# A change to a kernel

A Trainium2 kernel in raw Bass. Each change is traced through the code before it is run; then its result is given, and at the end why.

## The inputs

From the reference program:

~~~python
D_MODEL = 1024
BATCH = 1
SEQ = 1024
DEPTH = 1
N_BRANCH = 4
BW = 256
EPS = 1e-6
RWKV_HEADS = 4
RWKV_HEAD = BW // RWKV_HEADS
RWKV_DECAY_LORA = 64
RWKV_A_LORA = 64
RWKV_SHIFT_WIDTH = 3 * BW + RWKV_DECAY_LORA + RWKV_A_LORA
RWKV_LN_EPS = 64e-5
HGRN_HEADS = 4
HGRN_EXPAND = BW // HGRN_HEADS
HGRN_VHEAD = BW // HGRN_HEADS
HGRN_CHUNK = 64
RET_HEADS = 4
RET_VHEAD = BW // RET_HEADS
RET_QKHEAD = RET_VHEAD // 2
RET_QK = RET_HEADS * RET_QKHEAD
RET_CHUNK = 128
ROPE_BASE = 10000.0
LRU_BLOCKS = 4
LRU_BLOCK = BW // LRU_BLOCKS
CONV_WIDTH = 4
LRU_C = 8.0
IN_SPLITS = (
    BW, BW, BW, RWKV_DECAY_LORA, RWKV_A_LORA, BW,
    BW, BW, BW, BW,
    RET_QK, RET_QK, BW, BW,
    BW, BW,
    N_BRANCH * D_MODEL,
)
IN_WIDTH = sum(IN_SPLITS)
kernel_name = "hybrid_rwkv7_hgrn2_retnet_rglru_trunk"
~~~

The reference program's inputs, by name, type and shape:

~~~text
x: float32 [1, 1024, 1024]
c: float32 [1, 1024]
norm_g: float32 [1, 1024]
w_mod: float32 [1, 1024, 3072]
b_mod: float32 [1, 3072]
w_in: float32 [1, 1024, 7552]
rwkv_mu: float32 [1, 896]
rwkv_w0: float32 [1, 256]
rwkv_w2: float32 [1, 64, 256]
rwkv_a0: float32 [1, 256]
rwkv_a2: float32 [1, 64, 256]
rwkv_kk: float32 [1, 256]
rwkv_ka: float32 [1, 256]
rwkv_rk: float32 [1, 256]
rwkv_ln_g: float32 [1, 256]
rwkv_ln_b: float32 [1, 256]
hgrn_lb: float32 [1, 256]
hgrn_norm_g: float32 [1, 256]
ret_norm_g: float32 [1, 256]
lru_conv_w: float32 [1, 4, 256]
lru_conv_b: float32 [1, 256]
lru_wa: float32 [1, 4, 64, 64]
lru_ba: float32 [1, 256]
lru_wx: float32 [1, 4, 64, 64]
lru_bx: float32 [1, 256]
lru_lam: float32 [1, 256]
w_branch: float32 [1, 4, 256, 1024]
w_out: float32 [1, 1024, 1024]
final_g: float32 [1024]
~~~

## The kernel

This version passes the check below. Parts that the changes do not touch are left out, as marked.

~~~python
from contextlib import ExitStack
import numpy as np
import concourse.bass as bass
from concourse import mybir
F32 = mybir.dt.float32
F32R = mybir.dt.float32r
ACT = mybir.ActivationFunctionType
ALU = mybir.AluOpType
P = 128
T = 1024
D = 1024
BW = 256
KT = D // P
HALF = 512
NT = T // P
C = 64
RET_SCALE = 32 ** -0.5
EPS = 1e-6
RWKV_LN_EPS = 64e-5
LEVELS = (64, 32, 16, 8, 4, 2, 1)
NLOW = 6
AR, AK, AV, AWA, AG = 0, 2, 4, 6, 7
BQ, BF, BI, BG = 9, 11, 13, 15
CQ, CK, CV, CG = 17, 18, 19, 21
DX, DG = 23, 25
MG = 27
PARAMS = (("c", 8), ("norm_g", 8), ("b_mod", 16), ("mu", 7), ("w0", 2), ("a0", 2), ("kk", 2), ("ka", 2),
          ("rk", 2), ("ln_g", 2), ("ln_b", 2), ("lb", 2), ("hgrn_g", 2), ("ret_g", 2), ("conv_w", 8),
          ("conv_b", 2), ("ba", 2), ("bx", 2), ("lam", 2), ("eps", 1), ("ln_eps", 1), ("gamma_c", 1))
TABLES = (("ident", 128), ("blockones", 128), ("perm", 128), ("xi", 128), ("zeta", 128), ("decay", 512),
          ("low", NLOW * 32), ("m_rwkv", 128), ("lev", 6 * 64), ("up1", 64), ("eye64", 64), ("ret_head", 4))
def columns(fields):
    at, n = {}, 0
    for name, k in fields:
        at[name] = (n, n + k)
        n += k
    return at, n
PCOL, NPAR = columns(PARAMS)
TCOL, NTAB = columns(TABLES)
PROJ = {DX: 0, DX + 1: 1, DG: 2, DG + 1: 3, AR: 8, AR + 1: 9, AK: 10, AK + 1: 11, AV: 12, AV + 1: 13, AWA: 16,
        CQ: 20, CK: 21, CG: 6, CG + 1: 7, CV: 6, CV + 1: 7, BI: 10, BI + 1: 11, BQ: 0, BQ + 1: 1, AG: 2, AG + 1: 3, BG: 10, BG + 1: 11}
TIME_MAJOR = {CV: (22, 0), CV + 1: (22, 1), BI: (8, 0), BI + 1: (8, 1)}
GATED = (DG, DG + 1, CG, CG + 1, AG, AG + 1, BG, BG + 1)
BULK_D = [DX, DX + 1, DG, DG + 1]
BULK_A = [AR, AR + 1, AK, AK + 1, AV, AV + 1, AWA]
BULK_C = [CQ, CK, CV, CV + 1, CG, CG + 1]
BULK_B = [BF, BF + 1, AG, AG + 1, BI, BI + 1, BQ, BQ + 1, BG, BG + 1]
MERGE_BRANCHES = (3, 2, 0, 1)
MERGE_TILES = [(b, m) for b in MERGE_BRANCHES for m in (4, 5, 6, 7, 2, 3, 0, 1)]
BULK = (BULK_D + BULK_A + BULK_C + [MG + 8 * b + m for b, m in MERGE_TILES[:16]] + BULK_B
        + [MG + 8 * b + m for b, m in MERGE_TILES[16:]])
BULK_AT = {ct: n for n, ct in enumerate(BULK)}
Y_SLOT = {3: 2, 2: 6, 0: 2, 1: 10}
MERGED = 16
def build(nc, ins, out_d):
    x_d, w_mod_d, w_in_d, w_branch_d, w_out_d = (ins[n] for n in ("x", "w_mod", "w_in", "w_branch", "w_out"))
    with ExitStack() as ctx:
        def sb(name, shape, dt=F32):
            return ctx.enter_context(nc.sbuf_tensor(name, shape, dt))
        def sem(name):
            return ctx.enter_context(nc.semaphore(name))
        counts = {}
        def after(s):
            counts[s.name] = counts.get(s.name, 0) + 1
            return counts[s.name]
# ... lines 66 to 102 left out
        s_squares = sem("squares")
# ... lines 104 to 108 left out
        s_kz_tm_ready = sem("kz_tm_ready")
        s_ret_r_ready = sem("ret_r_ready")
        s_ret_q_ready = sem("ret_q_ready")
        s_ret_p_ready = sem("ret_p_ready")
# ... lines 113 to 142 left out
        s_b_z_ready = sem("b_z_ready")
        s_b_o_ready = sem("b_o_ready")
        s_b_s_ready = sem("b_s_ready")
        s_b_p_ready = sem("b_p_ready")
        s_b_scores_done = sem("b_scores_done")
        s_b_o_done = sem("b_o_done")
# ... lines 149 to 185 left out
        s_b_k_sig = sem("b_k_sig")
        s_b_gate_landed = sem("b_gate_landed")
        s_xr_landed = [sem(f"xr_landed{i}") for i in range(4)]
        s_final_g_landed = sem("final_g_landed")
# ... lines 190 to 195 left out
        s_vector_step = sem("vector_step")
# ... lines 197 to 208 left out
        slots = sb("slots", [P, 24, T])
# ... lines 210 to 216 left out
        bank = [ctx.enter_context(nc.psum_tensor(f"bank{i}", [P, HALF], F32)) for i in range(8)]
        def slot(i):
            return slots[:, i, :]
        def pair(i):
            return slots[:, i:i + 2, :]
        def pc(name, j=0):
            a = PCOL[name][0] + j
            return par[:, a:a + 1]
        def pcs(name):
            a, b = PCOL[name]
            return par[:, a:b]
        def tb(name):
            a, b = TCOL[name]
            return tab[:, a:b]
        def st(a, n):
            return stage[:, a:a + n]
# ... lines 233 to 260 left out
        def m13(h):
            return m_all[:, h % 2, 0, h // 2, :]
        def m24(h):
            return m_all[:, h % 2, 1, h // 2, :]
        xx = st(3844, 512).rearrange("p (a h t) -> p a h t", a=2, h=4)
        G = st(4356, 128)
# ... lines 267 to 280 left out
        OUT_W = (12, 13, 14, 15, 8, 9, 0, 1)
        def over(name, at, dt=F32):
            return nc.alloc_sbuf_tensor_at(name, [P, T], dt, offset=at)[:, :]
# ... lines 284 to 297 left out
        def _(sp):
            sp.dma_start(par[:, :], ins["params"]).then_inc(s_params_landed, 16)
            for i in range(NT // 2):
                sp.dma_start(slot(MERGED + i), x_d[0, i * P:(i + 1) * P, :]).then_inc(s_x_landed[i], 16)
# ... lines 302 to 306 left out
            for i in range(NT // 2, NT):
                sp.dma_start(slot(MERGED + i), x_d[0, i * P:(i + 1) * P, :]).then_inc(s_x_landed[i], 16)
            merge = 0
            for bi, ct in enumerate(BULK):
                if bi == 1:
                    for src, dst in ((ins["tables"][:, P:], tab[:, P:]), (ins["wa2"], wa2[:, :]),
                                     (ins["reset64"], reset)):
                        sp.dma_start(dst, src).then_inc(s_tables_landed, 16)
                    sp.wait_ge(s_lru_w_zero, 1)
                    for g, name in enumerate(("lru_wa", "lru_wx")):
                        for q in range(4):
                            j, r = q // 2, slice(64 * (q % 2), 64 * (q % 2) + 64)
                            sp.dma_start(lru_w[r, 2 * g + j, r], ins[name][0, q, :, :]).then_inc(
                                s_lru_w_landed, 16)
                for p in range(2):
# ... lines 322 to 326 left out
                if ct >= MG:
                    b, m = MERGE_TILES[merge]
                    if merge >= 2:
                        sp.wait_ge(s_br_done, 2 * (merge - 1))
                    src = w_branch_d[0, b, :, m * P:(m + 1) * P]
                    sp.dma_start(w_branch[merge % 2][:, :, :], src.rearrange("(k p) c -> p k c", p=P)).then_inc(
                        s_w_branch_landed[merge % 2], 16)
                    merge += 1
        @block.gpsimd
        def _(pool):
            nc.gpsimd.memset(lru_w[:, :, :], 0.0).then_inc(s_lru_w_zero, 1)
            def split_out_w(k):
                pool.wait_ge(s_x_landed[k], 32)
                if k < 4:
                    pool.wait_ge(s_y_ready[1], 4)
                else:
                    pool.wait_ge(s_gate_acc, 8)
                nc.gpsimd.tensor_copy(out_w_hi[k], out_w_raw[k]).then_inc(s_pool_step, 1)
                pool.wait_ge(s_pool_step, after(s_pool_step))
                nc.gpsimd.tensor_tensor(out_w_lo[k], out_w_raw[k], out_w_hi[k].bitcast(F32), ALU.subtract).then_inc(s_out_w_ready, 1)
# ... lines 347 to 377 left out
        def _(pe):
            mm = pe.matmul
            state = {"bi": 0, "merge": 0, "piece": 0, "turned": 0, "after_merge": False}
            def project(count):
                for _ in range(count):
# ... lines 383 to 385 left out
                    if state["after_merge"]:
                        pe.wait_ge(s_merged, 2 * state["merge"])
                        pe.wait_ge(s_evac, 2 * bi)
                        state["after_merge"] = False
# ... lines 390 to 394 left out
            def turn_tile(ct):
                bi = BULK_AT[ct]
                for n in range(2):
                    pe.wait_ge(s_evac, 2 * bi + n + 1)
                    for i4 in range(4):
                        last = pe.transpose(bank[(0 if bi % 2 == 0 else 2) + n][:, i4 * P:(i4 + 1) * P],
                                            slot(PROJ[ct])[:, n * HALF + i4 * P:n * HALF + (i4 + 1) * P], ident)
                    last.then_inc(s_tm_turned, 1)
                state["turned"] += 1
# ... lines 404 to 427 left out
            def project_part(part):
                bi = state["bi"]
                if part == 0:
                    pe.wait_ge(s_evac, 2 * bi - 2)
                    if BULK[bi - 2] in TIME_MAJOR:
                        pe.wait_ge(s_tm_ready, 4)
                stream(bi, BULK[bi], (0, 1) if bi % 2 == 0 else (2, 3), (part,))
            def fill(count):
                for _ in range(count):
                    merge_piece(state["piece"] % 10)
                    state["piece"] += 1
            def merge_piece(piece):
                bi, mi = state["bi"], state["merge"]
                if piece < 8:
                    if piece == 0:
# ... lines 443 to 456 left out
                if n == 1:
                    state["merge"] += 1
                    state["after_merge"] = True
            pe.wait_ge(s_ident_landed, 16)
# ... lines 461 to 509 left out
            def head_sums(src, turn):
                for j in range(2):
                    pe.wait_ge(s_squares, 2 * turn + j + 1)
                    for n in range(2):
                        mm(bank[4 + 2 * j + n][:, :], blockones,
                           slot(src + j)[:, n * HALF:(n + 1) * HALF], start=True, stop=True).then_inc(s_head_sums, 1)
# ... lines 516 to 534 left out
            v_c = pair(22).rearrange("p a t -> p (a t)").rearrange("p (i c) -> p i c", i=NT)
            pe.wait_ge(s_kz_tm_ready, 2)
            pe.wait_ge(s_ret_r_ready, 1)
            def ret_scores(i):
                pe.wait_ge(s_ret_q_ready, i + 1)
                if i >= 2:
                    pe.wait_ge(s_ret_p_ready, i - 1)
                mm(bank[5 + i % 2][:, :], slot(21)[:, i * P:(i + 1) * P], ret_q[i % 2], start=True, stop=True).then_inc(s_ret_s_done, 1)
            ret_scores(0)
            for i in range(NT):
                ts = slice(i * P, (i + 1) * P)
                if i + 1 < NT:
                    ret_scores(i + 1)
                mm(bank[4][:, 0:256], kz_tm[:, i, :], v_c[:, i, :], start=True, stop=True).then_inc(s_ret_kv_done, 1)
                project_part(i % 4)
                pe.wait_ge(s_ret_p_ready, i + 1)
                if i:
                    pe.wait_ge(s_ret_o_ready, i)
                for j in range(2):
                    mm(bank[7][:, j * P:(j + 1) * P], ret_r[:, j * P:(j + 1) * P], slot(16)[:, ts], start=True,
                       stop=False, skip_group_check=True)
                    for h in (2 * j, 2 * j + 1):
                        last = mm(bank[7][64 * (h % 2):64 * (h % 2) + 64, j * P:(j + 1) * P],
                                  v_c[:, i, 64 * h:64 * h + 64], ret_p[i % 2][:, h, :], start=False, stop=True,
                                  skip_group_check=True)
                last.then_inc(s_ret_o_done, 1)
                if i + 1 < NT:
                    pe.wait_ge(s_ret_r_ready, i + 2)
            fill(2)
            head_sums(16, 1)
            fill(2)
            pe.wait_ge(s_roots, 8)
            def turn(o, src):
                return pe.transpose(o, src, ident)
            def rwkv_products(i):
                ts = slice(i * P, (i + 1) * P)
                if i:
                    pe.wait_ge(s_a_y_ready, 2 * i)
                    pe.wait_ge(s_a_g_ready, 4 * i)
                pe.wait_ge(s_a_ends_ready, i + 1)
                turn(bank[4][:, 0:128], slot(12)[:, ts])
                turn(bank[4][:, 128:256], slot(13)[:, ts])
                for j in range(2):
                    turn(bank[4][:, 256 + j * P:384 + j * P], a_r[:, 2 * j:2 * j + 2, 0, :])
                turn(bank[5][:, 0:128], b_end[:, 0:2, :]).then_inc(s_a_tm1_done, 1)
                turn(bank[5][:, 128:256], b_end[:, 2:4, :])
# ... lines 581 to 600 left out
            def each(f):
                for h in range(4):
                    for c in range(2):
                        last = f(h, slice(64 * c, 64 * c + 64), c)
                return last
# ... lines 606 to 689 left out
            for i in range(NT):
                ts = slice(i * P, (i + 1) * P)
                pe.wait_ge(s_b_z_ready, i + 1)
                if i:
                    pe.wait_ge(s_b_o_ready, i)
                    pe.wait_ge(s_b_s_ready, 2 * i + 1)
                    pe.wait_ge(s_b_p_ready, i)
# ... lines 697 to 721 left out
                pe.wait_ge(s_b_s_ready, 2 * i + 1)
                for h in range(4):
                    j, r = h // 2, slice(64 * (h % 2), 64 * (h % 2) + 64)
                    hc = slice(64 * h, 64 * h + 64)
                    def o(a, b):
                        return bank[7][r, j * P + a:j * P + b]
                    mm(o(0, 128), h_s[r, j * 64:j * 64 + 64], h_qe[r, j, :], start=True, stop=False,
                       skip_group_check=True)
                    last = mm(o(0, 128), v_b[:, i, hc], h_p[:, h, :], start=False, stop=True, skip_group_check=True)
                last.then_inc(s_b_o_done, 1)
                pe.wait_ge(s_b_ke_ready, i + 1)
                for h in range(4):
                    j, r = h // 2, slice(64 * (h % 2), 64 * (h % 2) + 64)
                    hc = slice(64 * h, 64 * h + 64)
                    last = mm(bank[6][r, 384 + j * 64:448 + j * 64], ke_tm[:, hc], v_b[:, i, hc], start=True, stop=True)
                last.then_inc(s_b_snew_done, 1)
                fill(6 if i + 1 < NT else 3)
            pe.wait_ge(s_b_s_ready, 17)
            pe.wait_ge(s_squares, 8)
            for n in range(2):
                for j in range(2):
                    mm(bank[4 + 2 * j + n][:, :], blockones, slot(12 + j)[:, n * HALF:(n + 1) * HALF],
                       start=True, stop=True).then_inc(s_head_sums, 1)
            fill(83)
            pe.wait_ge(s_gate_acc, 8)
            pe.wait_ge(s_roots, 16)
            pe.wait_ge(s_ones2_ready, 1)
            for n in range(2):
                mm(bank[4 + n][:, :], ones2, slot(3)[:, n * HALF:(n + 1) * HALF], start=True, stop=True).then_inc(s_gate_done, 1)
            pe.wait_ge(s_out_w_ready, KT)
            pe.wait_ge(s_gate_read, 2)
            for tt in range(NT):
                for n in range(2):
                    bk = bank[(2 * tt + n) % 8]
                    if tt >= 4:
                        pe.wait_ge(s_out_read, 2 * (tt - 4) + n + 1)
                    if n == 0:
                        pe.wait_ge(s_merged_lo_ready, tt + 1)
                    for k in range(KT):
                        for q, (m, w) in enumerate(((merged_hi, out_w_hi), (merged_lo, out_w_hi),
# ... lines 762 to 767 left out
        def _(act):
            act.dma_start(ident, ins["tables"][:, 0:P]).then_inc(s_ident_landed, 16)
            def halves(n):
                return slice(n * HALF, (n + 1) * HALF)
            act.wait_ge(s_params_landed, 16)
            nc.scalar.activation(cond, pcs("c"), ACT.Silu).then_inc(s_cond_ready, 1)
            act.wait_ge(s_cond_ready, after(s_cond_ready))
            def squares_of_x(n):
                for i in range(4 * n, 4 * n + 4):
                    act.wait_ge(s_x_landed[i], 16)
                    nc.scalar.activation(scratch, slot(MERGED + i), ACT.Square, accum_out=ssq[:, i:i + 1])\
                        .then_inc(s_x_squares, 1)
                    act.wait_ge(s_x_squares, after(s_x_squares))
                half = slice(4 * n, 4 * n + 4)
                nc.scalar.activation(rs[:, half], ssq[:, half], ACT.Sqrt, scale=1.0 / D, bias=pc("eps"))\
                    .then_inc(s_x_rms, 1)
                act.wait_ge(s_x_rms, after(s_x_rms))
            def normalise_x(n):
                act.wait_ge(s_rs_ready, n + 1)
                for i in range(4 * n, 4 * n + 4):
                    nc.scalar.activation(slot(MERGED + i), slot(MERGED + i), ACT.Copy, scale=rs[:, i:i + 1])\
                        .then_inc(s_xn_ready, 1)
                    act.wait_ge(s_xn_ready, after(s_xn_ready))
# ... lines 791 to 794 left out
            for u in range(16):
                n, k = u // 8, u % 8
                act.wait_ge(s_hn_f32_ready, u + 1)
                nc.scalar.activation(hn_hi[:, k, halves(n)], hn_f32[u % 4], ACT.Copy).then_inc(s_hn_hi_ready, 1)
                act.wait_ge(s_hn_hi_ready, after(s_hn_hi_ready))
            act.wait_ge(s_lam_abs, 1)
# ... lines 801 to 804 left out
            act.wait_ge(s_lb_exp, after(s_lb_exp))
            state = {"bi": 0, "merge": 0}
            def evac(count):
                for _ in range(count):
# ... lines 809 to 811 left out
                    for n in range(2):
                        act.wait_ge(s_proj_done, 2 * bi + n + 1)
                        src = bank[banks[n]][:, :]
                        if ct in (BF, BF + 1):
                            nc.scalar.activation(b_f_raw[ct - BF][:, halves(n)], src, ACT.Copy).then_inc(s_evac, 1)
                            act.wait_ge(s_evac, after(s_evac))
                        else:
                            nc.scalar.activation(slot(PROJ[ct])[:, halves(n)], src,
                                                 ACT.Silu if ct in GATED else ACT.Copy).then_inc(s_evac, 1)
                            act.wait_ge(s_evac, after(s_evac))
                    state["bi"] += 1
            def evac_turned(ct, turned):
                bi = BULK_AT[ct]
                s0, j = TIME_MAJOR[ct]
                dst = pair(s0).rearrange("p a t -> p (a t)").rearrange("p (i c) -> p i c", i=NT)
                for n in range(2):
                    act.wait_ge(s_tm_turned, 2 * turned + n + 1)
                    nc.scalar.activation(dst[:, 4 * n:4 * n + 4, j * P:(j + 1) * P],
                                         bank[(0 if bi % 2 == 0 else 2) + n][:, :].rearrange("p (i c) -> p i c", c=P),
                                         ACT.Copy).then_inc(s_tm_ready, 1)
                    act.wait_ge(s_tm_ready, after(s_tm_ready))
            def merge_gate():
                bi, mi = state["bi"], state["merge"]
                for n in range(2):
                    act.wait_ge(s_proj_done, 2 * bi + n + 1)
                    if mi:
                        act.wait_ge(s_merged, 2 * (mi - 1) + n + 1)
                    nc.scalar.activation(sig[n], bank[n][:, :], ACT.Sigmoid).then_inc(s_evac, 1)
                    act.wait_ge(s_evac, after(s_evac))
                state["bi"] += 1
                state["merge"] += 1
            act.wait_ge(s_mod_read, 2)
            evac(4)
            for j in range(2):
                for g, bias in enumerate(("ba", "bx")):
                    for n in range(2):
                        act.wait_ge(s_gates_done, 4 * j + 2 * g + n + 1)
                        dst = slot(j) if g == 0 else slot(14 + j)
                        nc.scalar.activation(dst[:, halves(n)], bank[4 + 2 * g + n][:, :], ACT.Sigmoid,
                                             bias=pc(bias, j)).then_inc(s_gates_ready, 1)
                        act.wait_ge(s_gates_ready, after(s_gates_ready))
# ... lines 853 to 868 left out
            for j in range(2):
                for g, bias in enumerate(("w0", "a0")):
                    for n in range(2):
                        act.wait_ge(s_gates_done, 8 + 4 * j + 2 * g + n + 1)
                        dst = slot(j) if g == 0 else slot(14 + j)
                        nc.scalar.activation(dst[:, halves(n)], bank[4 + 2 * g + n][:, :], ACT.Sigmoid,
                                             bias=pc(bias, j)).then_inc(s_gates_ready, 1)
                        act.wait_ge(s_gates_ready, after(s_gates_ready))
            for j in range(2):
                act.wait_ge(s_a_kk_ready, j + 1)
                nc.scalar.activation(slot(18 + j), slot(4 + j), ACT.Square).then_inc(s_squares, 1)
                act.wait_ge(s_squares, after(s_squares))
            act.dma_start(slot(16), ins["cos"]).then_inc(s_cos_landed, 16)
            act.dma_start(slot(17), ins["sin"]).then_inc(s_sin_landed, 16)
            evac(1)
            for j in range(2):
                for n in range(2):
                    act.wait_ge(s_head_sums, 2 * j + n + 1)
                    nc.scalar.activation(slot(18 + j)[:, halves(n)], bank[4 + 2 * j + n][:, :], ACT.Sqrt)\
                        .then_inc(s_roots, 1)
                    act.wait_ge(s_roots, after(s_roots))
# ... lines 890 to 899 left out
            for i in range(NT):
# ... lines 901 to 905 left out
                if i % 4 == 3:
                    evac(1)
            def squares(src, tmp):
                for j in range(2):
                    nc.scalar.activation(slot(tmp + j), slot(src + j), ACT.Square).then_inc(s_squares, 1)
                    act.wait_ge(s_squares, after(s_squares))
            def roots(tmp, turn, scale, eps):
                for j in range(2):
                    act.wait_ge(s_head_sums, 4 * turn + 2 * j + 2)
                    for n in range(2):
                        nc.scalar.activation(slot(tmp + j)[:, halves(n)], bank[4 + 2 * j + n][:, :],
                                             ACT.Sqrt, scale=scale, bias=pc(eps)).then_inc(s_roots, 1)
                        act.wait_ge(s_roots, after(s_roots))
            def decays(i):
# ... lines 920 to 932 left out
                act.wait_ge(s_a_e_ready, after(s_a_e_ready))
            squares(18, 16)
            decays(0)
            roots(16, 1, 1.0 / 64, "eps")
            for i in range(NT):
# ... lines 938 to 942 left out
                act.wait_ge(s_a_tm_ready, after(s_a_tm_ready))
                merge_gate()
                act.wait_ge(s_a_p_done, i + 1)
                nc.scalar.activation(p_sb, bank[4][:, 0:256], ACT.Copy).then_inc(s_a_p_ready, 1)
# ... lines 947 to 961 left out
                if i + 1 < NT:
                    decays(i + 1)
                merge_gate()
            act.wait_ge(s_a_y_ready, 16)
            act.wait_ge(s_a_g_ready, 32)
# ... lines 967 to 970 left out
            act.wait_ge(s_merged, 32)
            act.dma_start(st(4352, T), ins["reset128"]).then_inc(s_reset128_landed, 16)
            for j in range(2):
                act.wait_ge(s_b_f_ready, j + 1)
# ... lines 975 to 977 left out
            act.wait_ge(s_a_centred, 4)
            squares(4, 6)
            act.wait_ge(s_a_rk_ready, 2)
            evac(1)
# ... lines 982 to 991 left out
                act.wait_ge(s_a_bonus_read, 2 * j + 2)
                nc.scalar.activation(slot(12 + j), b_f_raw[j], ACT.Sigmoid, scale=-1.0).then_inc(s_b_k_sig, 1)
                act.wait_ge(s_b_k_sig, after(s_b_k_sig))
            evac(2)
            for i in range(NT):
                act.wait_ge(s_b_scores_done, 2 * i + 1)
                nc.scalar.activation(ke_tm, bank[6][:, 0:256], ACT.Copy).then_inc(s_b_ke_ready, 1)
                act.wait_ge(s_b_ke_ready, after(s_b_ke_ready))
                act.wait_ge(s_b_o_done, i + 1)
                nc.scalar.activation(pair(6)[:, :, i * P:(i + 1) * P],
                                     bank[7][:, 0:256].rearrange("p (j t) -> p j t", j=2), ACT.Copy)\
                    .then_inc(s_b_o_ready, 1)
                act.wait_ge(s_b_o_ready, after(s_b_o_ready))
                if i + 1 < NT:
                    act.wait_ge(s_b_d_ready, i + 2)
                    nc.scalar.activation(dz[:, :, :, :], dz[:, :, :, :], ACT.Exp).then_inc(s_b_e_ready, 1)
                    act.wait_ge(s_b_e_ready, after(s_b_e_ready))
                    merge_gate()
            squares(6, 12)
            merge_gate()
            for n in range(2):
                for j in range(2):
                    act.wait_ge(s_head_sums, 12 + 2 * n + j + 1)
                    nc.scalar.activation(slot(12 + j)[:, halves(n)], bank[4 + 2 * j + n][:, :], ACT.Sqrt,
                                         scale=1.0 / 64, bias=pc("eps")).then_inc(s_roots, 1)
                    act.wait_ge(s_roots, after(s_roots))
            act.wait_ge(s_y_ready[1], 4)
            act.dma_start(slot(2), ins["b_gate"].partition_broadcast(P)).then_inc(s_b_gate_landed, 16)
            for k in range(KT):
                if k >= 4:
                    act.wait_ge(s_gate_acc, k - 3)
                    merge_gate()
                act.dma_start(gate_w[k % 4], w_mod_d[0, k * P:(k + 1) * P, 2 * D:3 * D]).then_inc(
                    s_w_mod_landed[k % 4], 16)
                act.dma_start(out_w_raw[k], w_out_d[0, k * P:(k + 1) * P, :]).then_inc(s_x_landed[k], 16)
            for _ in range(4):
                merge_gate()
            act.dma_start(xr[0], x_d[0, 0:P, :]).then_inc(s_xr_landed[0], 16)
            act.dma_start(final_g, ins["final_g"].partition_broadcast(P)).then_inc(s_final_g_landed, 16)
            def split_merged(tt):
                if tt >= 2:
                    act.wait_ge(s_out_done, 2 * (tt - 1))
                nc.scalar.activation(merged_hi[tt % 2].rearrange("p (k t) -> p k t", t=P),
                                     slots[:, MERGED:MERGED + KT, tt * P:(tt + 1) * P], ACT.Copy)\
                    .then_inc(s_merged_hi_ready, 1)
                act.wait_ge(s_merged_hi_ready, after(s_merged_hi_ready))
            act.wait_ge(s_merged, 64)
            split_merged(0)
            split_merged(1)
            for i in range(1, 4):
                act.dma_start(xr[i], x_d[0, i * P:(i + 1) * P, :]).then_inc(s_xr_landed[i], 16)
            for tt in range(NT):
                if tt + 2 < NT:
                    split_merged(tt + 2)
                act.wait_ge(s_h_ready, 2 * tt + 2)
                nc.scalar.activation(fin_squares, xr[tt % 4], ACT.Square, accum_out=ssq2[:, tt:tt + 1])\
                    .then_inc(s_h_squares, 1)
                act.wait_ge(s_h_squares, after(s_h_squares))
# ... lines 1050 to 1061 left out
        def _(dve):
            def halves(n):
                return slice(n * HALF, (n + 1) * HALF)
            MUL, ADD, SUB, MAX = ALU.mult, ALU.add, ALU.subtract, ALU.max
# ... lines 1066 to 1107 left out
            for u in range(17):
# ... lines 1109 to 1117 left out
                if u % 2 == 1:
                    v = u - 1
                    dve.wait_ge(s_hn_hi_ready, v + 1)
                    o = (slice(None), v % 8, halves(v // 8))
                    nc.vector.tensor_tensor(hn_lo[o], hn_f32[v % 4], hn_hi[o].bitcast(F32), SUB)\
                        .then_inc(s_hn_even_ready, 1)
# ... lines 1124 to 1208 left out
            for j in range(2):
                nc.vector.tensor_scalar(slot(4 + j), slot(10 + j), pc("kk", j), None, MUL).then_inc(s_a_kk_ready, 1)
                dve.wait_ge(s_a_kk_ready, after(s_a_kk_ready))
            for j in range(2):
                dve.wait_ge(s_gates_ready, 8 + 4 * (j + 1))
                a, k, ld = slot(14 + j), slot(10 + j), slot(j)
                nc.vector.tensor_scalar(slot(22 + j), a, 1.0, pc("ka", j), SUB, MUL).then_inc(s_vector_step, 1)
                dve.wait_ge(s_vector_step, after(s_vector_step))
                nc.vector.scalar_tensor_tensor(out=k, in0=slot(22 + j), scalar=1.0, in1=k, op0=ADD, op1=MUL)\
                    .then_inc(s_vector_step, 1)
                dve.wait_ge(s_vector_step, after(s_vector_step))
                nc.vector.tensor_scalar(ld, ld, float(-np.exp(-0.5)), None, MUL).then_inc(s_vector_step, 1)
                dve.wait_ge(s_vector_step, after(s_vector_step))
                dve.wait_ge(s_tables_landed, TAB_DMAS)
                nc.vector.tensor_tensor_scan(slot(22 + j), reset, ld, 0.0, MUL, ADD).then_inc(s_vector_step, 1)
                dve.wait_ge(s_vector_step, after(s_vector_step))
                nc.vector.tensor_copy(ld, slot(22 + j)).then_inc(s_a_b_ready, 1)
                dve.wait_ge(s_a_b_ready, after(s_a_b_ready))
            for j in range(2):
                dve.wait_ge(s_roots, 2 * j + 2)
                n, kk, a = slot(18 + j), slot(4 + j), slot(14 + j)
                nc.vector.tensor_scalar(n, n, 1e-12, None, MAX).then_inc(s_vector_step, 1)
                dve.wait_ge(s_vector_step, after(s_vector_step))
                nc.vector.reciprocal(n, n).then_inc(s_vector_step, 1)
                dve.wait_ge(s_vector_step, after(s_vector_step))
                nc.vector.scalar_tensor_tensor(out=kk, in0=kk, scalar=-1.0, in1=n, op0=MUL, op1=MUL)\
                    .then_inc(s_vector_step, 1)
                dve.wait_ge(s_vector_step, after(s_vector_step))
                nc.vector.scalar_tensor_tensor(out=a, in0=kk, scalar=-1.0, in1=a, op0=MUL, op1=MUL)\
                    .then_inc(s_a_norms_used, 1)
                dve.wait_ge(s_a_norms_used, after(s_a_norms_used))
            dve.wait_ge(s_cos_landed, 16)
            dve.wait_ge(s_sin_landed, 16)
            for q in range(2):
                for n in range(2):
                    dve.wait_ge(s_rot_done, 2 * q + n + 1)
                    s = slot(20 + q)[:, halves(n)]
                    nc.vector.tensor_tensor(rope_tmp[n], bank[4 + 2 * q + n][:, :], slot(17)[:, halves(n)], MUL)\
                        .then_inc(s_vector_step, 1)
                    dve.wait_ge(s_vector_step, after(s_vector_step))
                    nc.vector.tensor_tensor(s, s, slot(16)[:, halves(n)], MUL).then_inc(s_vector_step, 1)
                    dve.wait_ge(s_vector_step, after(s_vector_step))
                    nc.vector.tensor_tensor(s, s, rope_tmp[n], ADD).then_inc(s_vector_step, 1)
                    dve.wait_ge(s_vector_step, after(s_vector_step))
            def by_chunk(ap):
                return ap.rearrange("p (i t) -> p i t", t=P)
            def over_chunks(name):
                return tb(name).unsqueeze(1).to_broadcast([P, NT, P])
# ... lines 1257 to 1261 left out
            dve.wait_ge(s_vector_step, after(s_vector_step))
            nc.vector.memset(ret_r, 0.0).then_inc(s_ret_r_ready, 1)
            dve.wait_ge(s_ret_r_ready, after(s_ret_r_ready))
            heads = tb("ret_head").unsqueeze(2)
            def ret_mask_q(i):
                q_all = slot(20)[:, i * P:(i + 1) * P].unsqueeze(1).to_broadcast([P, 4, P])
                if i >= 2:
                    dve.wait_ge(s_ret_s_done, i - 1)
                nc.vector.tensor_tensor(ret_q[i % 2], q_all, heads.to_broadcast([P, 4, P]), MUL)\
                    .then_inc(s_ret_q_ready, 1)
                dve.wait_ge(s_ret_q_ready, after(s_ret_q_ready))
            ret_mask_q(0)
            ret_mask_q(1)
            for i in range(NT):
                dve.wait_ge(s_ret_kv_done, i + 1)
                nc.vector.tensor_tensor(ret_kv.rearrange("p (h v) -> p h v", h=4),
                                        bank[4][:, 0:256].rearrange("p (h v) -> p h v", h=4),
                                        heads.to_broadcast([P, 4, C]), MUL).then_inc(s_vector_step, 1)
                dve.wait_ge(s_vector_step, after(s_vector_step))
                if i >= 2:
                    dve.wait_ge(s_ret_o_done, i - 1)
                dve.wait_ge(s_ret_s_done, i + 1)
                nc.vector.tensor_tensor(ret_p[i % 2].rearrange("p h t -> p (h t)"), bank[5 + i % 2][:, :],
                                        tb("decay"), MUL).then_inc(s_ret_p_ready, 1)
                dve.wait_ge(s_ret_p_ready, after(s_ret_p_ready))
                if i + 2 < NT:
                    ret_mask_q(i + 2)
                dve.wait_ge(s_ret_o_done, i + 1)
                nc.vector.scalar_tensor_tensor(out=ret_r, in0=ret_r, scalar=pc("gamma_c"), in1=ret_kv,
                                               op0=MUL, op1=ADD).then_inc(s_ret_r_ready, 1)
                dve.wait_ge(s_ret_r_ready, after(s_ret_r_ready))
            def normed(o, tmp, turn, gain, g, final):
                for j in range(2):
                    dve.wait_ge(s_roots, 4 * turn + 2 * j + 2)
                    nc.vector.reciprocal(slot(tmp + j), slot(tmp + j)).then_inc(s_vector_step, 1)
                    dve.wait_ge(s_vector_step, after(s_vector_step))
                    nc.vector.tensor_tensor(slot(o + j), slot(o + j), slot(tmp + j), MUL).then_inc(s_vector_step, 1)
                    dve.wait_ge(s_vector_step, after(s_vector_step))
                    nc.vector.scalar_tensor_tensor(out=slot(g + j), in0=slot(o + j), scalar=pc(gain, j),
                                                   in1=slot(g + j), op0=MUL, op1=MUL).then_inc(final, 1)
                    dve.wait_ge(final, after(final))
            nc.vector.memset(Ep[:, :, 0:1], 1.0).then_inc(s_a_starts_ready, 1)
            dve.wait_ge(s_a_starts_ready, after(s_a_starts_ready))
            state = {"merge": 0}
            def merge():
                mi = state["merge"]
                b, m = MERGE_TILES[mi]
                bi = BULK_AT[MG + 8 * b + m]
                for n in range(2):
                    dve.wait_ge(s_evac, 2 * bi + n + 1)
                    dve.wait_ge(s_br_done, 2 * mi + n + 1)
                    o = slot(MERGED + m)[:, halves(n)]
                    if mi == 4 and n == 0:
                        dve.wait_ge(s_y_ready[2], 2)
                    if mi < 8:
                        nc.vector.tensor_tensor(o, sig[n], bank[2 + n][:, :], MUL).then_inc(s_merged, 1)
                        dve.wait_ge(s_merged, after(s_merged))
                    else:
                        nc.vector.tensor_tensor(sig[n], sig[n], bank[2 + n][:, :], MUL).then_inc(s_vector_step, 1)
                        dve.wait_ge(s_vector_step, after(s_vector_step))
                        nc.vector.tensor_tensor(o, o, sig[n], ADD).then_inc(s_merged, 1)
                        dve.wait_ge(s_merged, after(s_merged))
                state["merge"] += 1
            nc.vector.memset(G, 0.0).then_inc(s_a_g_zero, 1)
            dve.wait_ge(s_a_g_zero, after(s_a_g_zero))
            def prep(i):
                tsl = slice(i * P, (i + 1) * P)
                def four(s):
                    return pair(s)[:, :, tsl].rearrange("p j (c t) -> p j c t", t=C)
                def jc(ap):
                    return ap.rearrange("p (j c) t -> p j c t", c=2)
# ... lines 1333 to 1351 left out
            for i in range(NT):
# ... lines 1353 to 1359 left out
                def heads_of(a, par):
                    return xx[:, a, :, :].rearrange("p (j o) t -> p j o t", o=2)[:, :, par, :]
# ... lines 1362 to 1369 left out
                def lev(l):
                    return tb("lev")[:, l * C:(l + 1) * C].unsqueeze(1).to_broadcast([P, 4, C])
# ... lines 1372 to 1380 left out
                for l in range(1, 6):
# ... lines 1382 to 1391 left out
                    if i == 0 and l < 5:
                        j, n = (l - 1) // 2, (l - 1) % 2
                        dve.wait_ge(s_roots, 4 + l)
                        q = slot(16 + j)[:, halves(n)]
                        nc.vector.reciprocal(q, q).then_inc(s_ret_norm_ready, 1)
                        dve.wait_ge(s_ret_norm_ready, after(s_ret_norm_ready))
                merge()
                for c in range(2):
                    n = 2 * i + c
# ... lines 1401 to 1423 left out
                if i + 1 < NT:
                    prep(i + 1)
                merge()
            for j in range(2):
                dve.wait_ge(s_b_f_sig, j + 1)
# ... lines 1429 to 1433 left out
            for j in range(2):
                for n in range(2):
                    dve.wait_ge(s_a_mean_done, 2 * j + n + 1)
                    y = slot(4 + j)[:, halves(n)]
                    nc.vector.scalar_tensor_tensor(out=y, in0=bank[4 + 2 * j + n][:, :], scalar=-1.0 / 64,
                                                   in1=y, op0=MUL, op1=ADD).then_inc(s_a_centred, 1)
# ... lines 1440 to 1467 left out
            for j in range(2):
# ... lines 1469 to 1476 left out
                for n in range(2):
                    dve.wait_ge(s_a_bonus_done, 2 * j + n + 1)
                    nc.vector.tensor_tensor(q[:, halves(n)], slot(12 + j)[:, halves(n)],
                                            bank[4 + 2 * j + n][:, :], MUL).then_inc(s_a_bonus_read, 1)
                    dve.wait_ge(s_a_bonus_read, after(s_a_bonus_read))
# ... lines 1482 to 1495 left out
            def decayed(i):
                tsl = slice(i * P, (i + 1) * P)
                dve.wait_ge(s_b_e_ready, i + 1)
                q, k = pair(0)[:, :, tsl], pair(12)[:, :, tsl]
                for li, hl in enumerate(LEVELS):
                    zz = dz[:, li, :, :].rearrange("p j (n s) -> p j n s", s=2 * hl)
                    kk = k.rearrange("p j (n s) -> p j n s", s=2 * hl)
                    qq = q.rearrange("p j (n s) -> p j n s", s=2 * hl)
                    nc.vector.tensor_tensor(zz[:, :, :, 0:hl], zz[:, :, :, 0:hl], kk[:, :, :, 0:hl], MUL)\
                        .then_inc(s_vector_step, 1)
                    dve.wait_ge(s_vector_step, after(s_vector_step))
                    nc.vector.tensor_tensor(zz[:, :, :, hl:2 * hl], zz[:, :, :, hl:2 * hl],
                                            qq[:, :, :, hl:2 * hl], MUL).then_inc(s_vector_step, 1)
                    dve.wait_ge(s_vector_step, after(s_vector_step))
                nc.vector.tensor_copy(e_last, dz[:, 7, :, P - 1:P].rearrange("p j t -> p (j t)"))\
                    .then_inc(s_vector_step, 1)
                dve.wait_ge(s_vector_step, after(s_vector_step))
                nc.vector.tensor_tensor(h_qe, dz[:, 7, :, :], q, MUL).then_inc(s_vector_step, 1)
                dve.wait_ge(s_vector_step, after(s_vector_step))
                nc.vector.tensor_tensor(dz[:, 8, :, :], dz[:, 8, :, :], k, MUL).then_inc(s_b_z_ready, 1)
                dve.wait_ge(s_b_z_ready, after(s_b_z_ready))
            decayed(0)
            for i in range(NT):
# ... lines 1519 to 1541 left out
                        dve.wait_ge(s_vector_step, after(s_vector_step))
                for nb in range(4):
                    r = slice(32 * nb, 32 * nb + 32)
                    nc.vector.tensor_copy(h_p[r, :, 32 * nb:32 * nb + 32], h_diag[r, :, :])\
                        .then_inc(s_vector_step if nb < 3 else s_b_p_ready, 1)
                    dve.wait_ge(s_vector_step if nb < 3 else s_b_p_ready, after(s_vector_step if nb < 3 else s_b_p_ready))
                if i + 1 < NT:
                    exponents(i + 1)
                dve.wait_ge(s_b_snew_done, i + 1)
                for j in range(2):
                    nc.vector.scalar_tensor_tensor(out=h_s[:, j * 64:(j + 1) * 64],
                                                   in0=h_s[:, j * 64:(j + 1) * 64],
                                                   scalar=e_last[:, j:j + 1],
                                                   in1=bank[6][:, 384 + j * 64:448 + j * 64], op0=MUL,
                                                   op1=ADD).then_inc(s_b_s_ready, 1)
                    dve.wait_ge(s_b_s_ready, after(s_b_s_ready))
                if i + 1 < NT:
                    decayed(i + 1)
                merge()
            for j in range(2):
                nc.vector.scalar_tensor_tensor(out=slot(10 + j), in0=slot(6 + j), scalar=pc("hgrn_g", j),
                                               in1=slot(10 + j), op0=MUL, op1=MUL).then_inc(s_vector_step, 1)
                dve.wait_ge(s_vector_step, after(s_vector_step))
            for n in range(2):
                for j in range(2):
                    dve.wait_ge(s_roots, 12 + 2 * n + j + 1)
                    q, y = slot(12 + j)[:, halves(n)], slot(10 + j)[:, halves(n)]
                    nc.vector.reciprocal(q, q).then_inc(s_vector_step, 1)
                    dve.wait_ge(s_vector_step, after(s_vector_step))
                    nc.vector.tensor_tensor(y, y, q, MUL).then_inc(s_y_ready[1], 1)
                    dve.wait_ge(s_y_ready[1], after(s_y_ready[1]))
            nc.vector.memset(ones2, 1.0).then_inc(s_ones2_ready, 1)
            dve.wait_ge(s_ones2_ready, after(s_ones2_ready))
            for k in range(KT):
                if k >= 4:
                    merge()
                dve.wait_ge(s_w_mod_landed[k % 4], 32 + 16 * (k // 4 + 1))
                if k == 0:
                    nc.vector.tensor_scalar(slot(3), gate_w[0], cond[:, 0:1], None, MUL).then_inc(s_gate_acc, 1)
                    dve.wait_ge(s_gate_acc, after(s_gate_acc))
                else:
                    nc.vector.scalar_tensor_tensor(out=slot(3), in0=gate_w[k % 4],
                                                   scalar=cond[:, k:k + 1], in1=slot(3), op0=MUL, op1=ADD)\
                        .then_inc(s_gate_acc, 1)
                    dve.wait_ge(s_gate_acc, after(s_gate_acc))
            for _ in range(4):
                merge()
            dve.wait_ge(s_b_gate_landed, 16)
            for n in range(2):
                dve.wait_ge(s_gate_done, n + 1)
                nc.vector.tensor_tensor(slot(2)[:, halves(n)], slot(2)[:, halves(n)], bank[4 + n][:, :], ADD)\
                    .then_inc(s_gate_read, 1)
                dve.wait_ge(s_gate_read, after(s_gate_read))
            def split_merged(tt):
                dve.wait_ge(s_merged_hi_ready, tt + 1)
                tt_hi = merged_hi[tt % 2].rearrange("p (k t) -> p k t", t=P)
                nc.vector.tensor_tensor(merged_lo[tt % 2].rearrange("p (k t) -> p k t", t=P),
                                        slots[:, MERGED:MERGED + KT, tt * P:(tt + 1) * P],
                                        tt_hi.bitcast(F32), SUB).then_inc(s_merged_lo_ready, 1)
                dve.wait_ge(s_merged_lo_ready, after(s_merged_lo_ready))
# ... lines 1602 to 1604 left out
            for i in range(NT):
                dve.wait_ge(s_xr_landed[i % 4], 16 * (i // 4 + 1))
                for n in range(2):
                    dve.wait_ge(s_out_done, 2 * i + n + 1)
                    tmp = fin_tmp[:, halves(n)]
                    nc.vector.tensor_tensor(tmp, bank[(2 * i + n) % 8][:, :], slot(2)[:, halves(n)], MUL)\
                        .then_inc(s_out_read, 1)
                    dve.wait_ge(s_out_read, after(s_out_read))
                    nc.vector.tensor_tensor(xr[i % 4][:, halves(n)], xr[i % 4][:, halves(n)], tmp, ADD)\
                        .then_inc(s_h_ready, 1)
                    dve.wait_ge(s_h_ready, after(s_h_ready))
# ... lines 1616 to 1623 left out
TAB_DMAS = 48
# ... lines 1625 to 1661 left out
def kernel(**inputs):
# ... lines 1663 to 1666 left out
    def cols(v):
        return v.reshape(-1, P).T
    fields = {
        "c": cols(a["c"]), "norm_g": cols(a["norm_g"]), "b_mod": cols(a["b_mod"][0, :2 * D]), "mu": cols(a["rwkv_mu"]),
        "w0": cols(a["rwkv_w0"]), "a0": cols(a["rwkv_a0"]), "kk": cols(a["rwkv_kk"]), "ka": cols(a["rwkv_ka"]),
        "rk": cols(a["rwkv_rk"]), "ln_g": cols(a["rwkv_ln_g"]), "ln_b": cols(a["rwkv_ln_b"]), "lb": cols(a["hgrn_lb"]),
        "hgrn_g": cols(a["hgrn_norm_g"]), "ret_g": cols(a["ret_norm_g"]), "conv_w": cols(a["lru_conv_w"]),
# ... lines 1674 to 1677 left out
    arrays = {
        "x": a["x"], "w_mod": a["w_mod"], "w_in": a["w_in"], "w_branch": a["w_branch"], "w_out": a["w_out"],
        "params": np.concatenate([fields[n] for n, _ in PARAMS], 1), "wa2": np.concatenate([a["rwkv_w2"][0], a["rwkv_a2"][0]], 0),
        "lru_wa": a["lru_wa"], "lru_wx": a["lru_wx"], "b_gate": a["b_mod"][0, 2 * D:], "final_g": a["final_g"],
        "tables": consts["tables"], "cos": consts["cos"], "sin": consts["sin"],
        "reset64": consts["reset64"], "reset128": consts["reset128"],
# ... lines 1684 to 1686 left out
    ins = {n[3:]: nc.dram_tensor(n, v.shape, F32, kind="ExternalInput").ap() for n, v in arrays.items()}
    out = nc.dram_tensor("out", (1, T, D), F32, kind="ExternalOutput").ap()
    build(nc, ins, out)
    r = _run(nc, [arrays], core_ids=[0])
    return r.results[0]["out"]
~~~

## The check

Each version is built for the chip and then run in the instruction-level simulator with its race detector on. The run must end, and the outputs must be finite and agree with the reference within bounds. A version can fail by a data race, a semaphore race, a deadlock, NaN or inf, wrong values, a read of memory that it has not written, or a refusal by the build. The simulator fills memory that was never written with NaN and refuses most reads of bytes that still belong to an earlier tile.

## Change 1, to the kernel above

~~~diff
--- before.py
+++ after.py
@@ -550,6 +550,7 @@
                 pe.wait_ge(s_ret_p_ready, i + 1)
                 if i:
                     pe.wait_ge(s_ret_o_ready, i)
+                    pe.wait_ge(s_ret_r_ready, i + 1)
                 for j in range(2):
                     mm(bank[7][:, j * P:(j + 1) * P], ret_r[:, j * P:(j + 1) * P], slot(16)[:, ts], start=True,
                        stop=False, skip_group_check=True)
@@ -558,8 +559,6 @@
                                   v_c[:, i, 64 * h:64 * h + 64], ret_p[i % 2][:, h, :], start=False, stop=True,
                                   skip_group_check=True)
                 last.then_inc(s_ret_o_done, 1)
-                if i + 1 < NT:
-                    pe.wait_ge(s_ret_r_ready, i + 2)
             fill(2)
             head_sums(16, 1)
             fill(2)
@@ -737,9 +736,9 @@
                 last.then_inc(s_b_snew_done, 1)
                 fill(6 if i + 1 < NT else 3)
             pe.wait_ge(s_b_s_ready, 17)
-            pe.wait_ge(s_squares, 8)
             for n in range(2):
                 for j in range(2):
+                    pe.wait_ge(s_squares, 6 + 2 * n + j + 1)
                     mm(bank[4 + 2 * j + n][:, :], blockones, slot(12 + j)[:, n * HALF:(n + 1) * HALF],
                        start=True, stop=True).then_inc(s_head_sums, 1)
             fill(83)
@@ -1007,16 +1006,19 @@
                     nc.scalar.activation(dz[:, :, :, :], dz[:, :, :, :], ACT.Exp).then_inc(s_b_e_ready, 1)
                     act.wait_ge(s_b_e_ready, after(s_b_e_ready))
                     merge_gate()
-            squares(6, 12)
-            merge_gate()
+            for n in range(2):
+                for j in range(2):
+                    nc.scalar.activation(slot(12 + j)[:, halves(n)], slot(6 + j)[:, halves(n)], ACT.Square)\
+                        .then_inc(s_squares, 1)
+                    act.wait_ge(s_squares, after(s_squares))
             for n in range(2):
                 for j in range(2):
                     act.wait_ge(s_head_sums, 12 + 2 * n + j + 1)
                     nc.scalar.activation(slot(12 + j)[:, halves(n)], bank[4 + 2 * j + n][:, :], ACT.Sqrt,
                                          scale=1.0 / 64, bias=pc("eps")).then_inc(s_roots, 1)
                     act.wait_ge(s_roots, after(s_roots))
+            merge_gate()
             act.wait_ge(s_y_ready[1], 4)
-            act.dma_start(slot(2), ins["b_gate"].partition_broadcast(P)).then_inc(s_b_gate_landed, 16)
             for k in range(KT):
                 if k >= 4:
                     act.wait_ge(s_gate_acc, k - 3)
@@ -1024,6 +1026,7 @@
                 act.dma_start(gate_w[k % 4], w_mod_d[0, k * P:(k + 1) * P, 2 * D:3 * D]).then_inc(
                     s_w_mod_landed[k % 4], 16)
                 act.dma_start(out_w_raw[k], w_out_d[0, k * P:(k + 1) * P, :]).then_inc(s_x_landed[k], 16)
+            act.dma_start(slot(2), ins["b_gate"].partition_broadcast(P)).then_inc(s_b_gate_landed, 16)
             for _ in range(4):
                 merge_gate()
             act.dma_start(xr[0], x_d[0, 0:P, :]).then_inc(s_xr_landed[0], 16)
@@ -1226,15 +1229,12 @@
                 dve.wait_ge(s_a_b_ready, after(s_a_b_ready))
             for j in range(2):
                 dve.wait_ge(s_roots, 2 * j + 2)
-                n, kk, a = slot(18 + j), slot(4 + j), slot(14 + j)
+                n, kk = slot(18 + j), slot(4 + j)
                 nc.vector.tensor_scalar(n, n, 1e-12, None, MAX).then_inc(s_vector_step, 1)
                 dve.wait_ge(s_vector_step, after(s_vector_step))
                 nc.vector.reciprocal(n, n).then_inc(s_vector_step, 1)
                 dve.wait_ge(s_vector_step, after(s_vector_step))
                 nc.vector.scalar_tensor_tensor(out=kk, in0=kk, scalar=-1.0, in1=n, op0=MUL, op1=MUL)\
-                    .then_inc(s_vector_step, 1)
-                dve.wait_ge(s_vector_step, after(s_vector_step))
-                nc.vector.scalar_tensor_tensor(out=a, in0=kk, scalar=-1.0, in1=a, op0=MUL, op1=MUL)\
                     .then_inc(s_a_norms_used, 1)
                 dve.wait_ge(s_a_norms_used, after(s_a_norms_used))
             dve.wait_ge(s_cos_landed, 16)
@@ -1290,6 +1290,10 @@
                 nc.vector.scalar_tensor_tensor(out=ret_r, in0=ret_r, scalar=pc("gamma_c"), in1=ret_kv,
                                                op0=MUL, op1=ADD).then_inc(s_ret_r_ready, 1)
                 dve.wait_ge(s_ret_r_ready, after(s_ret_r_ready))
+                if i < 2:
+                    nc.vector.scalar_tensor_tensor(out=slot(14 + i), in0=slot(4 + i), scalar=-1.0,
+                                                   in1=slot(14 + i), op0=MUL, op1=MUL).then_inc(s_vector_step, 1)
+                    dve.wait_ge(s_vector_step, after(s_vector_step))
             def normed(o, tmp, turn, gain, g, final):
                 for j in range(2):
                     dve.wait_ge(s_roots, 4 * turn + 2 * j + 2)
@@ -1557,7 +1561,8 @@
                     dve.wait_ge(s_b_s_ready, after(s_b_s_ready))
                 if i + 1 < NT:
                     decayed(i + 1)
-                merge()
+                    merge()
+            dve.wait_ge(s_b_o_ready, NT)
             for j in range(2):
                 nc.vector.scalar_tensor_tensor(out=slot(10 + j), in0=slot(6 + j), scalar=pc("hgrn_g", j),
                                                in1=slot(10 + j), op0=MUL, op1=MUL).then_inc(s_vector_step, 1)
@@ -1570,6 +1575,7 @@
                     dve.wait_ge(s_vector_step, after(s_vector_step))
                     nc.vector.tensor_tensor(y, y, q, MUL).then_inc(s_y_ready[1], 1)
                     dve.wait_ge(s_y_ready[1], after(s_y_ready[1]))
+            merge()
             nc.vector.memset(ones2, 1.0).then_inc(s_ones2_ready, 1)
             dve.wait_ge(s_ones2_ready, after(s_ones2_ready))
             for k in range(KT):
~~~

### Trace

1. The diff, in order.
   - PE retention loop: the `s_ret_r_ready` wait moves from the end of trip i (value i+2) to before the bank 7 matmuls of trip i ≥ 1 (value i+1).
   - PE last head sums: one `s_squares` wait for 8 becomes four waits, `6 + 2 * n + j + 1`.
   - ACT: `squares(6, 12)` becomes four half-width squares of slots 6/7 into 12/13. The following `merge_gate()` moves after the square roots.
   - ACT: the `b_gate` DMA into slot 2 moves from before the k loop to after it.
   - DVE: the product into slots 14/15 leaves the norms loop, where the kk product now increments `s_a_norms_used`. It reappears in retention trips 0 and 1.
   - DVE HGRN loop: `merge()` runs for i < 7 only. A wait `s_b_o_ready >= 8` is added, and one `merge()` follows the four `s_y_ready[1]` increments.

2. Does `ret_r` still reach the PE in time? The memset gives `s_ret_r_ready` 1, and DVE trip i gives i+2.
   - PE trip 0 is covered by the wait for 1 before the loop.
   - Trip 1 waits for 2 (the update of DVE trip 0), trip 4 for 5, and trip 7 for 8 (the update of trip 6).
   - In the other direction, DVE overwrites `ret_r` in trip i only after `s_ret_o_done >= i + 1`.

   Both directions stay ordered.

3. The removed wait also stood before the next `mm(bank[4][:, 0:256], ...)`. Can kv of trip i+1 overwrite bank 4 while DVE reads kv of trip i? DVE reads bank 4 into `ret_kv`, waits on `s_vector_step`, and only then issues the op that increments `s_ret_p_ready` to i+1. PE trip i waits `s_ret_p_ready, i + 1` before its bank 7 matmuls, so kv of trip i+1 comes after the read. The later `ret_r` update uses SBUF `ret_kv`, not bank 4. For i=0, p_ready 1 covers it; for i=6, p_ready 7. After trip 7, head sums into bank 4 follow p_ready 8.

4. The same wait preceded `ret_scores(i + 1)`.
   - In trip 1, `ret_scores(2)` writes bank 5. It waits q_ready 3 and p_ready 1, and the latter means scores 0 were read from bank 5.
   - In trip 6, `ret_scores(7)` writes bank 6 after p_ready 6, so scores 5 have been read.
   - For `ret_q[0]`, mask 2 waits `s_ret_s_done >= 1`.

   Is there a cycle? DVE trip 0 issues mask 2 before waiting o_done 1, and PE trip 0 reaches o_done 1 with p_ready 1 only. PE trip 1 then needs r_ready 2, which DVE gives after o_done 1. The chain advances.

5. Is the delayed product legal and timely?
   - At i=0 it is slot 14 = -slot 4 * slot 14; at i=1, slots 15 and 5. These match the old j=0,1, with float operands in SBUF on the Vector engine, the same form as before.
   - kk was completed with its `s_a_norms_used` wait on DVE.
   - Slots 4/5 and 14/15 already had to stay intact across this loop, since finished kk and a values were held there. The printed evacuations near it go to other slots (CG to 6/7, CV through 6/7 to 22/23).
   - RWKV `prep` and `decays` are partly left out. `prep` runs later on DVE. `decays(0)` on ACT follows the retention loop, whose last output needs p_ready 8, after both products.

   Lines 347 to 377 of the Pool block and 890 to 905 of ACT are left out, so a reader of slot 14 there cannot be excluded. No printed line shows one.

6. Counts. `s_a_norms_used` keeps one increment per j, and the kk product is the last use of norms slot 18+j. For `s_vector_step`, two increments leave and two come, and each wait takes its value from `after`. No constant shifts.

7. `s_squares`: 2 from kk, 2 from `squares(18, 16)`, 2 from `squares(4, 6)`, making 6. The new ones give 7 to 10. PE waits for 7 (slot 12 half 0, bank 4), 8 (slot 13 half 0, bank 6), 9 (slot 12 half 1, bank 5) and 10 (slot 13 half 1, bank 7), in the ACT order n, then j.
   - Bank 7 was last read by ACT at i=7, before square 7.
   - DVE reads of bank 6 end by `s_b_s_ready` 17.
   - ACT read bank 6 into `ke_tm` before its squares.

8. May ACT write slots 12/13 then? `decayed(7)` reads `pair(12)`. ACT has waited `s_b_o_done` 8; PE's trip 7 waited `s_b_z_ready` 8, the last op of `decayed(7)`. The roots wait for head sums 13 to 16, in matching order, and touch only the half PE has finished.

9. Now the merges. DVE: 16 in RWKV, then 7 in the loop (mi 16 to 22), 1, 4 and 4, giving 32. ACT: 16, 7 in the loop, 1, 4, 4, also 32. Each side keeps its order. Could the move deadlock? PE issues its four head sums before `fill(83)`, and besides `s_b_s_ready` 17 they need only squares, which ACT now issues without a gate between. The roots finish, then ACT runs gate 23, whose projection comes from PE's fills. Its sig wait is `s_merged` 45 and 46, from merge 22. DVE needs roots 13 to 16, gives y_ready 4, then takes merge 23 with ACT's gate already issued ahead of ACT's `s_y_ready[1]` wait. `merge_piece` is partly left out, but nothing printed makes merge 23 wait on a later item.

10. DVE reads slot 6+j after its loop. Merge 23 formerly tied this to ACT's later work; now `dve.wait_ge(s_b_o_ready, NT)` gives 8 of ACT's 8 increments, so the last columns of slots 6/7 are written. Meanwhile ACT only reads slots 6/7. Slots 10/11 were evacuated before BULK's merges 16 onward, and merges 16 to 22 waited for later `s_evac` values.

11. The riskiest place is slot 2. `Y_SLOT[0]` = 2, and mi=23 is branch 0, so its PE matmuls read slots 2/3. With DVE's merge 23 now after y_ready 4, that semaphore no longer proves those reads finished. A DMA into slot 2 right there would race. It is now after the k loop: at k=4 ACT waits `s_gate_acc` 1, which DVE gives only after merge 23, which waited `s_br_done` 47 and 48. At k=7 it waits for 4. The DVE writes to slot 3 also follow merge 23. Both closed.

12. `gate_w` and `out_w_raw` DMAs, and Pool's `split_out_w` for k < 4, still start at y_ready 4. What could they now hit? Their addresses are partly left out. Merge 23 and its matmuls use sig, banks 0 to 3, `w_branch`, slot 17 and hn data, all needed again by merges 24 to 31, so these buffers could not be overlaid already. Slots 2/3 are the exception: slot 3 accumulates the gate and slot 2 holds `b_gate`, so neither can hold those weights.

13. k loop progress: DVE k=0 to 3 need DMAs that ACT issued before its first gate_acc wait. ACT k=4 runs gate 24 after gate_acc 1 and `s_merged` 47, 48; DVE k=4 merges 24 and then uses the k=4 DMA. At k=7 ACT waits 4 and merged up to 54, and DVE has merged 26 by then. `s_b_gate_landed` is awaited only after DVE's last merges, and ACT issues that DMA before its last four gates. No cycle.

14. Weighing: every moved wait has a replacement chain, and no count breaks. The riskiest new access is the `b_gate` DMA into slot 2, closed by `act.wait_ge(s_gate_acc, k - 3)` behind DVE's merge 23. The remaining doubt is an unseen reader of slots 14/15. The forecast is that the version passes.

Verdict before the run: it passes the check (chance of passing: 90 in 100).

### Result

The version passed the check.

## Why change 1 passed

A near version failed with a data race:

~~~text
RaceCondition: Single-core race (core 0)
READ(slots) without proper synchronization with prior op WRITE(slots) which is Activation instruction #310, but this READ is only synchronized with Activation instructions through #309.
Prior Instruction I-9023 : ACT Activation wait:S[b_o_done]>=8 out=[dt.float32@slots_set+7040:[[24576, 128], [1024, 2], [1, 128]]] in=[dt.float32@bank7_set:[[512, 128], [1, 256]], 0, 1, 0] func=ActivationFunctionType.Copy  update:S[b_o_ready]++1
[cut]
~~~

From that version to this one:

~~~diff
--- before.py
+++ after.py
@@ -1020,5 +1020,4 @@
             merge_gate()
             act.wait_ge(s_y_ready[1], 4)
-            act.dma_start(slot(2), ins["b_gate"].partition_broadcast(P)).then_inc(s_b_gate_landed, 16)
             for k in range(KT):
                 if k >= 4:
@@ -1028,4 +1027,5 @@
                     s_w_mod_landed[k % 4], 16)
                 act.dma_start(out_w_raw[k], w_out_d[0, k * P:(k + 1) * P, :]).then_inc(s_x_landed[k], 16)
+            act.dma_start(slot(2), ins["b_gate"].partition_broadcast(P)).then_inc(s_b_gate_landed, 16)
             for _ in range(4):
                 merge_gate()
@@ -1563,4 +1563,5 @@
                     decayed(i + 1)
                     merge()
+            dve.wait_ge(s_b_o_ready, NT)
             for j in range(2):
                 nc.vector.scalar_tensor_tensor(out=slot(10 + j), in0=slot(6 + j), scalar=pc("hgrn_g", j),
~~~

The easiest place to break it is the DVE read `in0=slot(6 + j)` after the HGRN loop. ACT's last copy of `bank[7]` writes columns 896 to 1023 of slots 6 and 7 and gives `s_b_o_ready` 8. The old trip 7 `merge()` protected the read: it waited on `s_evac` from a gate that ACT issued after that copy and after `squares(6, 12)`. The change postpones this merge, so `dve.wait_ge(s_b_o_ready, NT)` must take over.

The near version lacks that line. Its message names the copy, #310: `b_o_done>=8`, output at element 7040 = 6 * 1024 + 896, bank 7 as input. The reader is cut; likely it is the `scalar_tensor_tensor` on `slot(6 + j)`. "Only through #309" fits the remaining chain: the `ke_tm` copy, `s_b_ke_ready` 8, PE, `s_b_snew_done` 8, DVE. That chain stops one ACT instruction short.

The deciding rule comes from the code and the message: a wait covers only ACT work up to the increment it awaits. The same message cannot appear here, since 8 is reached only when the eighth copy completes.

The trace in hindsight. The forecast was right. Step 10 decided it: it saw that merge 23 had ordered the read and that `s_b_o_ready` at 8 replaces it. Recounted: squares 7 to 10, merge 23's `s_merged` 45 and 46, `s_br_done` 47 and 48, and 32 merges on both sides agree. Step 5 rested on left-out lines for readers of slots 14/15 and for ACT's retention loop, step 9 on `merge_piece`, and step 12 on buffer addresses; the pass settles these for the simulator only. Step 11's slot 2 chain holds; its violation was not run on its own. The chip was not run.

To carry over. When a change postpones a call whose inner waits also ordered a neighbouring read, find the last write of those bytes on the other engine and check that a remaining or new wait reaches that write's increment or that of a later compute instruction of that engine.
